# A change to a kernel

A Trainium2 kernel in Tile. Each change is traced through the code before it is run; then its result is given, and at the end why.

## The inputs

From the reference program:

~~~python
D_MODEL = 1024
BATCH = 1
SEQ = 512
DEPTH = 2
HEAD_DIM = 64
A_Q_HEADS = 8
A_KV_HEADS = 2
A_GROUP = A_Q_HEADS // A_KV_HEADS
WINDOW = 128
BLOCK = 128
ROPE_THETA = 500000.0
ROPE_DIM = HEAD_DIM // 4
A_WIDTH = A_Q_HEADS * HEAD_DIM
KV_WIDTH = A_KV_HEADS * HEAD_DIM
B_GROUPS = 8
B_GROUP_DIM = 64
B_WIDTH = B_GROUPS * B_GROUP_DIM
CHUNK = 128
EVEN_IN_WIDTH = A_WIDTH + 2 * KV_WIDTH + 2 * B_WIDTH
EVEN_MIX_WIDTH = A_WIDTH + B_WIDTH
POOL_WINDOWS = (2, 4, 8, 16)
POOL_GROUPS = len(POOL_WINDOWS)
POOL_WIDTH = D_MODEL
POOL_GROUP_DIM = POOL_WIDTH // POOL_GROUPS
MEM_LEN = 256
X_HEADS = 4
X_HEAD_DIM = D_MODEL // X_HEADS
N_EXPERTS = 16
N_EXPERT_GROUPS = 4
EXPERTS_PER_GROUP = N_EXPERTS // N_EXPERT_GROUPS
TOP_K = 2
D_EXPERT = D_MODEL // 2
ALPHA = (2.0 * DEPTH) ** 0.25
BETA = (8.0 * DEPTH) ** -0.25
LN_EPS = 1e-5
kernel_name = "hybrid_swa_sgu_pool_memxattn_groupmoe"
~~~

The reference program's inputs, by name, type and shape:

~~~text
x: float32 [1, 512, 1024]
mem: float32 [1, 256, 1024]
positions: int32 [1, 512]
router_w: float32 [1024, 16]
router_bias: float32 [16]
l0_w_in: float32 [1024, 1792]
l0_sinks: float32 [8]
l0_sgu_ln_g: float32 [512]
l0_sgu_ln_b: float32 [512]
l0_sgu_w: float32 [8, 128, 128]
l0_sgu_b: float32 [8, 128]
l0_w_out: float32 [1024, 1024]
l0_ln1_g: float32 [1024]
l0_ln1_b: float32 [1024]
l0_xq: float32 [1024, 1024]
l0_xkv: float32 [1024, 2048]
l0_xo: float32 [1024, 1024]
l0_ln2_g: float32 [1024]
l0_ln2_b: float32 [1024]
l0_e_gate: float32 [16, 1024, 512]
l0_e_up: float32 [16, 1024, 512]
l0_e_down: float32 [16, 512, 1024]
l0_ln3_g: float32 [1024]
l0_ln3_b: float32 [1024]
l1_w_in: float32 [1024, 1024]
l1_pool_w: float32 [4, 256, 256]
l1_pool_scale: float32 [1024]
l1_w_out: float32 [1024, 1024]
l1_ln1_g: float32 [1024]
l1_ln1_b: float32 [1024]
l1_xq: float32 [1024, 1024]
l1_xkv: float32 [1024, 2048]
l1_xo: float32 [1024, 1024]
l1_ln2_g: float32 [1024]
l1_ln2_b: float32 [1024]
l1_e_gate: float32 [16, 1024, 512]
l1_e_up: float32 [16, 1024, 512]
l1_e_down: float32 [16, 512, 1024]
l1_ln3_g: float32 [1024]
l1_ln3_b: float32 [1024]
~~~

## The kernel

This version passes the check below. Parts that the changes do not touch are left out, as marked.

~~~python
import math
from contextlib import ExitStack
import concourse.bass as bass
import concourse.tile as tile
from concourse import mybir
from concourse._compat import with_exitstack
from concourse.bass import ds
from concourse.masks import make_identity
F32 = mybir.dt.float32
F32R = mybir.dt.float32r
BF = mybir.dt.bfloat16
I32 = mybir.dt.int32
AF = mybir.ActivationFunctionType
ALU = mybir.AluOpType
AX = mybir.AxisListType
ENG = mybir.EngineType
PSUM = bass.MemoryType.PSUM
DRAM = bass.MemoryType.DRAM
D = 1024
KC = D // 128
SEQ = 512
NT = SEQ // 128
MEM = 256
NE = 16
DE = 512
ALPHA = 4.0 ** 0.25
EPS = 1e-5
NEG = -1.0e30
LOW = -3.0e38
SKIP = 8192
UNITS = 44
MM_BANKS = 4
DEPTH = 4
MOE_DEPTH = {"l0_": 25, "l1_": 29}
SHARED = [None, None, False, False]
STAT1 = "VVVA"
BIAS1 = "PPPV"
TURN_AT = 9
V_BEFORE = 1
POOLED = (2,)
PLOOK = 1
NORM_FROM = 4
IN_FLIGHT = 4
GATE_DEPTH = {"l0_": 26, "l1_": 33}
LAST_AHEAD = 1
POOL_W_SPLITS = 2
XO_DEPTH = {"l0_": 18, "l1_": 22}
END_DEPTH = 8
LOOK = 3
MOE_LOOK = 3
SPLIT_AT = 3
ORDER = mybir.DependencyInfo(mybir.DependencyClass.Sync, mybir.DependencyReason.DATA)
INV_FREQ = [1.0, 0.1939227432012558, 0.03760603070259094, 0.007292664609849453,
            0.0014142135623842478, 0.00027424818236552154, 5.3182957344688475e-05,
            1.0313385246263351e-05]
def two_pi_parts():
    parts, rest = [], 2.0 * math.pi
    for _ in range(3):
        m, e = math.frexp(rest)
        p = math.ldexp(math.floor(m * 256.0), e - 8)
        parts.append(p)
        rest -= p
    return parts + [rest]
def dram_rows(ap, n):
    return bass.AP(tensor=ap.tensor, offset=ap.offset, ap=[[0, 128], [1, n]])
@with_exitstack
def kernel_body(ctx: ExitStack, tc: tile.TileContext, I, out, stop=None):
    nc = tc.nc
    pool = lambda name, bufs, **kw: ctx.enter_context(tc.tile_pool(name=name, bufs=bufs, **kw))
    consts = pool("consts", 1)
    units = pool("units", UNITS)
# ... lines 72 to 76 left out
    vec = nc.vector
    mm = nc.tensor.matmul
    transpose = nc.tensor.transpose
    def unit(shape, dt=F32, name="u"):
        return units.tile(shape, dt, name=name, tag="u")
    def mmt(name="mm"):
        return mmp.tile([128, 512], F32, name=name, tag="mm")
    def tpt(name="tp"):
        return tpp.tile([128, 4, 128], F32, name=name, tag="tp")
    def sm(shape, dt=F32, name="sm", bufs=None):
        bufs = bufs or (1 if name[:2] in ("r_", "r4", "r1", "o_") else 2)
        return small.tile(shape, dt, name=name, tag=name, bufs=bufs)
    def tok(t):
        return slice(t * 128, (t + 1) * 128)
    class Stream:
        def __init__(self):
            self.specs, self.span = [], {}
            self.on_pool = set()
            self.raw, self.ready = {}, {}
            self.loaded = self.split = 0
            self.depth, self.look = DEPTH, LOOK
            self.after, self.loads = None, []
            self.limit = self.last_ahead = 1 << 30
        def plan(self, key, w):
            k, n = w.shape
            a = 1024 // n
            first = len(self.specs)
            for i in range(0, k // 128, a):
                self.specs.append((w[i * 128:(i + a) * 128].rearrange("(j p) n -> p j n", p=128), a, n))
            self.span[key] = (first, len(self.specs))
        def pump(self, upto):
            while self.loaded < min(upto, self.limit, len(self.specs)):
                ap, a, n = self.specs[self.loaded]
                raw = unit([128, a, n], name="raw")
                self.last = nc.sync.dma_start(raw, ap)
                self.loads.append(self.last)
                for other in [self.after] + self.loads[-1 - IN_FLIGHT:-IN_FLIGHT]:
                    if other is not None:
                        tc.add_manual_dep(self.last.ins, other.ins.name, ORDER, reason="urgent transfers go first")
                self.after = None
                self.raw[self.loaded] = raw
                self.loaded += 1
        def prepare(self, upto):
            while self.split < min(upto, len(self.specs)):
                i = self.split
                self.pump(i + 1 + self.depth)
                raw = self.raw.pop(i)
                _, a, n = self.specs[i]
                hi = unit([128, a, n], F32R, name="whi")
                first = act(hi, raw, AF.Copy)
                lo = unit([128, a, n], F32R, name="wlo")
                eng = nc.gpsimd if i in self.on_pool else vec
                self.last_split = [first, eng.tensor_sub(lo, raw, hi.bitcast(F32))]
                self.ready[i] = (a, hi, lo)
                self.split += 1
        def take(self, key):
            return Taken(self, *self.span[key])
    class Taken:
        def __init__(self, stream, first, end):
            self.stream, self.first, self.end = stream, first, end
        def __getitem__(self, k):
            st = self.stream
            i = self.first + k // st.specs[self.first][1]
            st.prepare(max(i + 1, min(i + 1 + st.look, st.last_ahead)))
            a, hi, lo = st.ready[i]
            return hi[:, k % a], lo[:, k % a]
    W = Stream()
    halves = lambda key, w, c0=0: [W.plan((key, n), w[:, c0 + n * 512:c0 + (n + 1) * 512]) for n in range(2)]
    def plan():
        w_in = I["l0_w_in"]
        W.plan("q", w_in[:, 0:512])
        W.plan("kv", w_in[:, 512:768])
        W.plan("bv", w_in[:, 1280:1792])
        W.plan("bu", w_in[:, 768:1280])
        halves("l0_k", I["l0_xkv"])
        for p in ("l0_", "l1_"):
            if p == "l1_":
                halves("l1_v", I["l1_xkv"], D)
                W.plan(("w_in", 1), I["l1_w_in"][:, 512:])
                W.plan(("w_in", 0), I["l1_w_in"][:, :512])
                W.plan("pool_w", I["l1_pool_w"].rearrange("g c d -> (g c) d"))
            halves(p + "w_out", I[p + "w_out"])
            halves(p + "xq", I[p + "xq"])
            if p == "l0_":
                halves("l0_v", I["l0_xkv"], D)
            halves(p + "xo", I[p + "xo"])
            if p == "l0_":
                halves("l1_k", I["l1_xkv"])
            wg, wu, wd = I[p + "e_gate"], I[p + "e_up"], I[p + "e_down"]
            W.plan((p, "g", 0), wg[0])
            W.plan((p, "u", 0), wu[0])
            for e in range(NE):
                if e + 1 < NE:
                    W.plan((p, "g", e + 1), wg[e + 1])
                W.plan((p, "d", e), wd[e])
                if e + 1 < NE:
                    W.plan((p, "u", e + 1), wu[e + 1])
    plan()
    first, end = W.span["pool_w"]
    W.on_pool.update(range(first, first + POOL_W_SPLITS))
    ident = consts.tile([128, 128], F32, name="ident")
    make_identity(nc, ident)
    X = []
    for t in range(NT):
        x = consts.tile([128, D], F32, name=f"x{t}")
        nc.sync.dma_start(x, I["x"][0, tok(t)])
        X.append(x)
        W.pump(t + 1)
    half_neg = consts.tile([128, 16], F32, name="half_neg")
    vec.memset(half_neg, -0.5)
    class Split:
        def __init__(self, n=SEQ, name="xT"):
            self.per = 1024 // n
            self.h = [unit([128, self.per, n], F32R, name + "h") for _ in range(KC // self.per)]
            self.l = [unit([128, self.per, n], F32R, name + "l") for _ in range(KC // self.per)]
        def hi(self, k, s=slice(None)):
            return self.h[k // self.per][:, k % self.per, s]
        def lo(self, k, s=slice(None)):
            return self.l[k // self.per][:, k % self.per, s]
    class SplitHalves:
        def __init__(self, name):
            self.h, self.l = ([[unit([128, 4, 256], F32R, name + i) for _ in range(2)] for _ in range(2)] for i in "hl")
        def at(self, part, k, s):
            half, a = s.start // 256, s.start % 256
            return part[half][k // 4][:, k % 4, a:a + s.stop - s.start]
        def hi(self, k, s):
            return self.at(self.h, k, s)
        def lo(self, k, s):
            return self.at(self.l, k, s)
    def split_to(hi, lo, src):
        act(hi, src, AF.Copy)
        vec.tensor_sub(lo, src, hi.bitcast(F32))
    def transpose_split(rows, dst, t, chunks=range(KC)):
        s = tok(t)
        step = min(dst.per, 4)
        for c0 in chunks[::4]:
            tp = tpt()
            for j in range(4):
                transpose(tp[:, j], rows(c0 + j), ident)
            for j in range(0, 4, step):
                i, o = (c0 + j) // dst.per, (c0 + j) % dst.per
                split_to(dst.h[i][:, o:o + step, s], dst.l[i][:, o:o + step, s], tp[:, j:j + step])
    def x_rows(t):
        return lambda c: X[t][:, c * 128:(c + 1) * 128]
    def turn_x(xT, t):
        transpose_split(x_rows(t), xT, t)
        yield
    def mm3(ps, sh, sl, mh, ml, first, last):
        mm(ps, sh, mh, start=first, stop=False)
        mm(ps, sh, ml, start=False, stop=False)
        return mm(ps, sl, mh, start=False, stop=last)
    def rows_together(xT, w, n, evac):
        acc = [mmt() for _ in range(NT)]
        for k in range(KC):
            h, l = w[k]
            for t in range(NT):
                mm3(acc[t][:, :n], xT.hi(k, tok(t)), xT.lo(k, tok(t)), h, l, k == 0, k == KC - 1)
        for t in range(NT):
            evac(t, acc[t][:, :n])
    def rows_of_tile(xT, w, n, t):
        ps = mmt()[:, :n]
        for k in range(KC):
            h, l = w[k]
            mm3(ps, xT.hi(k, tok(t)), xT.lo(k, tok(t)), h, l, k == 0, k == KC - 1)
        return ps
    def cols(xT, w, evac):
        acc = [mmt() for _ in range(4)]
# ... lines 244 to 254 left out
    def all_cols(xT, w, evac, chunks=range(4)):
        acc = {m: mmt() for m in chunks}
        for k in range(KC):
            h, l = w[k]
            for m in chunks:
                s = tok(m)
                mm3(acc[m], h[:, s], l[:, s], xT.hi(k), xT.lo(k), k == 0, k == KC - 1)
        for m in chunks:
            evac(m, acc[m])
    class Norm:
        def __init__(self, g, b):
            self.g = unit([128, D], name="ln_g")
            nc.gpsimd.dma_start(self.g, dram_rows(g, D))
            self.b = unit([128, D], name="ln_b")
            nc.gpsimd.dma_start(self.b, dram_rows(b, D))
            self.st = {}
        def residual(self, t, n, ps):
            xs = X[t][:, n * 512:(n + 1) * 512]
            vec.scalar_tensor_tensor(xs, xs, ALPHA, ps, op0=ALU.mult, op1=ALU.add)
            self.stats_of(t, n, xs)
        def rs_of(self, var, scale=1.0):
            rs = sm([128, 2], name="ln_rs", bufs=4)
            vec.tensor_scalar(rs[:, 0:1], var, scale, EPS, op0=ALU.mult, op1=ALU.add)
            nc.gpsimd.tensor_tensor(rs[:, 1:2], rs[:, 0:1], half_neg[:, 0:1], op=ALU.pow)
            return rs[:, 1:2]
        def stats_of(self, t, n, src):
            if t not in self.st:
                self.st[t] = sm([128, 2, 6], name="ln_st", bufs=5)
            vec.bn_stats(self.st[t][:, n], src)
        def norm(self, t, src=None, on_pool=False):
            mv = sm([128, 2], name="ln_mv", bufs=4)
            vec.bn_aggr(mv, self.st[t])
            self.apply(t, src or [X[t]], mv[:, 0:1], ALU.subtract, self.rs_of(mv[:, 1:2]), on_pool)
        def shared_norm(self, t, src=None, on_pool=False):
            src = src or [X[t]]
            mv = sm([128, 6], name="ln_sums", bufs=4)
            junk = unit([128, D], name="junk")
            c = D // len(src)
            for n, a in enumerate(src):
                act(junk[:, :c], a, AF.Copy, accum_out=mv[:, n:n + 1])
            if len(src) == 2:
                vec.tensor_tensor(mv[:, 0:1], mv[:, 0:1], mv[:, 1:2], op=ALU.add)
            vec.tensor_scalar_mul(mv[:, 2:3], mv[:, 0:1], -1.0 / D)
            for n, a in enumerate(src):
                act(junk[:, :c], a, AF.Square, bias=mv[:, 2:3], accum_out=mv[:, 3 + n:4 + n])
            if len(src) == 2:
                vec.tensor_tensor(mv[:, 3:4], mv[:, 3:4], mv[:, 4:5], op=ALU.add)
            self.apply(t, src, mv[:, 2:3], ALU.add, self.rs_of(mv[:, 3:4], 1.0 / D), on_pool)
        def apply(self, t, src, mean, op, rs, on_pool):
            x, c = X[t], D // len(src)
            for n, a in enumerate(src):
                s = slice(n * c, (n + 1) * c)
                vec.scalar_tensor_tensor(x[:, s], a, mean, self.g[:, s], op0=op, op1=ALU.mult)
            if on_pool:
                act(x, x, AF.Copy, scale=rs)
                nc.gpsimd.tensor_tensor(x, x, self.b, op=ALU.add)
            else:
                vec.scalar_tensor_tensor(x, x, rs, self.b, op0=ALU.mult, op1=ALU.add)
    def project_and_norm(xT, key, ln, then, fill=iter(())):
        rows_together(xT, W.take((key, 0)), 512, lambda t, ps: ln.residual(t, 0, ps))
        w = W.take((key, 1))
        live = []
        def advance():
            for g in list(live):
                if next(g, live) is live:
                    live.remove(g)
        for t in range(NT):
            ln.residual(t, 1, rows_of_tile(xT, w, 512, t))
            ln.norm(t)
            advance()
            live.append(then(t))
        while live:
            next(fill, None)
            advance()
    def mem_split():
        mT = Split(MEM, "memT")
        for t in range(2):
            rows = unit([128, D], name="mem")
            nc.gpsimd.dma_start(rows, I["mem"][0, tok(t)])
            transpose_split(lambda c: rows[:, c * 128:(c + 1) * 128], mT, t)
        return mT
    def mem_keys(key, mT, kT):
        for n in range(2):
            w = W.take((key, n))
            for m in range(4):
                ps = mmt()[:, :MEM]
                s = tok(m)
                for k in range(KC):
                    h, l = w[k]
                    mm3(ps, h[:, s], l[:, s], mT.hi(k), mT.lo(k), k == 0, k == KC - 1)
                act(kT[n][:, m], ps, AF.Copy)
                yield
    def mem_values(key, mT, v):
        for n in range(2):
            w = W.take((key, n))
            for t in range(2):
                act(v[t][:, n * 512:(n + 1) * 512], rows_of_tile(mT, w, 512, t), AF.Copy)
                yield
    def steps(gen, n):
        for _ in range(n):
            next(gen, None)
    def rope_tables():
        pos_i = sm([128, NT], I32, name="pos_i", bufs=1)
        nc.gpsimd.dma_start(pos_i, I["positions"][0].rearrange("(t p) -> p t", p=128))
        pos = sm([128, NT], name="pos", bufs=1)
        vec.tensor_copy(pos, pos_i)
        inv = sm([128, 8], name="inv", bufs=1)
        for j, f in enumerate(INV_FREQ):
            nc.gpsimd.memset(inv[:, j:j + 1], f)
        ang = sm([128, NT, 8], name="ang", bufs=1)
        vec.tensor_tensor(ang, pos[:, :, None].to_broadcast([128, NT, 8]),
                          inv[:, None, :].to_broadcast([128, NT, 8]), op=ALU.mult)
        magic = 12582912.0
        cs = []
        for name, quarter in (("cos", 0.25), ("sin", 0.0)):
            n = sm([128, NT, 8], name="turns")
            vec.tensor_scalar(n, ang, 1.0 / (2.0 * math.pi), quarter, op0=ALU.mult, op1=ALU.add)
            vec.tensor_scalar_add(n, n, magic)
            vec.tensor_scalar_add(n, n, -magic)
            r = sm([128, NT, 8], name="angle")
            src = ang
            for p in two_pi_parts():
                vec.scalar_tensor_tensor(r, n, -p, src, op0=ALU.mult, op1=ALU.add)
                src = r
            if quarter:
                vec.tensor_scalar_add(r, r, math.pi / 2.0)
            vec.tensor_scalar(r, r, 3.1415925, -3.1415925, op0=ALU.min, op1=ALU.max)
            o = consts.tile([128, NT, 2, 8], F32, name=name)
# ... lines 383 to 386 left out
    def even_mixer(xT):
        qr = [unit([128, 2, 512], name="q") for _ in range(2)]
        kv = unit([128, NT, 256], name="kv")
        w = W.take("q")
        W.look = 0
        acc = [mmt() for _ in range(NT)]
        def products(t, i):
            for k in range(2 * i, 2 * i + 2):
                mm3(acc[t], xT.hi(k, tok(t)), xT.lo(k, tok(t)), *w[k], k == 0, k == KC - 1)
        with tc.manual_schedule(engines={ENG.PE, ENG.Activation, ENG.DVE}):
            transpose_split(x_rows(0), xT, 0)
# ... lines 398 to 407 left out
        W.look = LOOK
        for t in range(NT):
            act(qr[t // 2][:, t % 2], acc[t], AF.Copy)
        setup = ExitStack()
        for i in W.last_split:
            setup.enter_context(tc.issue_after(i.ins))
        cos, sin = rope_tables()
        sk8 = consts.tile([128, 8], F32, name="sinks8")
        nc.gpsimd.dma_start(sk8, dram_rows(I["l0_sinks"], 8))
        sk = consts.tile([128, 2, 4], F32, name="sinks")
# ... lines 418 to 422 left out
        mask = consts.tile([128, 256], F32, name="band")
# ... lines 424 to 455 left out
        def scores(b, g):
# ... lines 457 to 459 left out
            S = unit([128, 4, 256], name="S")
# ... lines 461 to 481 left out
        def values(b, g, S, den):
            blocks = [b - 1, b] if b else [b]
            nb = len(blocks)
            PT = unit([128, 4, 2, 128], name="PT")
# ... lines 486 to 505 left out
        def dense():
            for key, dst in (("bv", bv), ("bu", bu)):
                w = W.take(key)
                for t in range(NT):
                    act(dst[t // 2][:, t % 2], rows_of_tile(xT, w, 512, t), AF.Gelu_apprx_tanh)
                    yield
# ... lines 512 to 514 left out
        bs = consts.tile([128, 8], F32, name="sgu_b")
        nc.gpsimd.dma_start(bs, I["l0_sgu_b"].rearrange("g t -> t g"))
        per_group = lambda a: a[:, :, None].to_broadcast([128, 8, 64])
        def gate_norm(t):
# ... lines 519 to 531 left out
            vec.tensor_tensor(v2, v2, gbt[:, 0], op=ALU.mult)
            vec.tensor_tensor(v2, v2, gbt[:, 1], op=ALU.add)
        def gate_mix(t):
            v2, u2 = bv[t // 2][:, t % 2], bu[t // 2][:, t % 2]
            v3 = v2.rearrange("p (g c) -> p g c", g=8)
            ps = mmt()
            for g in range(8):
                mm(ps[:, g * 64:(g + 1) * 64], wsT[:, g], v3[:, g], start=True, stop=True)
            vec.tensor_tensor(v3, ps.rearrange("p (g c) -> p g c", g=8), per_group(bs), op=ALU.add)
            vec.tensor_tensor(u2, u2, v2, op=ALU.mult)
        fill = dense()
        pend = None
        rotate(0)
        for b in range(NT):
            if b + 1 < NT:
                rotate(b + 1)
            for g in range(2):
                s = scores(b, g)
                steps(fill, 1)
                if pend:
                    values(*pend)
# ... lines 553 to 558 left out
        nc.gpsimd.dma_start(ws, I["l0_sgu_w"].rearrange("g t s -> t g s"))
        nc.gpsimd.affine_select(ws, ws, pattern=[[0, 8], [-1, 128]], base=0, channel_multiplier=1,
                                compare_op=ALU.is_ge, fill=0.0)
        wsT = unit([128, 8, 128], name="sgu_wT")
        for q in range(2):
            tp = tpt()
            for j in range(4):
                transpose(tp[:, j], ws[:, 4 * q + j], ident)
            act(wsT[:, 4 * q:4 * q + 4], tp, AF.Copy)
        memT = mem_split()
        mem_kT = [unit([128, 4, MEM], name="mkT") for _ in range(2)]
        fill = mem_keys("l0_k", memT, mem_kT)
        values(*pend)
        mT = Split(name="mixT")
        for t in range(NT):
            gate_mix(t)
            transpose_split(lambda c: mixA[t // 2][:, t % 2, c * 128:(c + 1) * 128], mT, t, range(4))
            steps(fill, 1)
            transpose_split(lambda c: bu[t // 2][:, t % 2, (c - 4) * 128:(c - 3) * 128], mT, t, range(4, 8))
        steps(fill, 9)
        return mT, memT, mem_kT
    def odd_mixer(xT, done):
        inv = consts.tile([128, 16], F32, name="inv_count")
        for j in range(16):
            nc.gpsimd.memset(inv[:, j:j + 1], 1.0 / (j + 1))
        psc = consts.tile([128, KC], F32, name="pool_scale")
        nc.gpsimd.dma_start(psc, I["l1_pool_scale"].rearrange("(c p) -> p c", p=128))
        pT = Split(name="poolT")
        def pooled(g, h):
            win = 2 << g
            src, sh = h, 1
            eng = nc.gpsimd if g in POOLED else vec
            bufs = [unit([128, 2, SEQ], name="sums") for _ in range(min(g + 1, 2))]
            while sh < win:
                d = bufs[0] if src is not bufs[0] else bufs[1]
                eng.tensor_copy(d[:, :, :sh], src[:, :, :sh])
                eng.tensor_tensor(d[:, :, sh:], src[:, :, sh:], src[:, :, :SEQ - sh], op=ALU.add)
                src, sh = d, 2 * sh
            edge = src[:, :, :win - 1]
            vec.tensor_tensor(edge, edge, inv[:, None, :win - 1].to_broadcast([128, 2, win - 1]), op=ALU.mult)
            vec.tensor_tensor(edge, edge, h[:, :, :win - 1], op=ALU.subtract)
            rest = src[:, :, win - 1:]
            vec.scalar_tensor_tensor(rest, rest, 1.0 / win, h[:, :, win - 1:], op0=ALU.mult, op1=ALU.subtract)
            split_to(pT.h[g], pT.l[g], src)
        hT = {g: unit([128, 2, SEQ], name="hT") for g in (2, 3, 0, 1)}
        evac = lambda n: lambda m, ps: act(hT[2 * n + m // 2][:, m % 2], ps, AF.Copy)
        yield from cols(xT, W.take(("w_in", 1)), evac(1))
        W.prepare(W.span[("w_in", 0)][1])
        pooled(3, hT[3])
        pooled(2, hT[2])
        w = W.take(("w_in", 0))
        for g in (1, 0):
            all_cols(xT, w, evac(0), (2 * g, 2 * g + 1))
            pooled(g, hT[g])
        W.look = PLOOK
        w = W.take("pool_w")
        mT = Split(name="mapT")
        for g in (3, 2, 1, 0):
            for m in range(2):
                ps = mmt()
                for k in range(2):
                    h, l = w[2 * g + k]
                    mm3(ps, h[:, tok(m)], l[:, tok(m)], pT.hi(2 * g + k), pT.lo(2 * g + k), k == 0, k == 1)
                c = 2 * g + m
                act(mT.hi(c), ps, AF.Copy, scale=psc[:, c:c + 1])
                vec.scalar_tensor_tensor(mT.lo(c), ps, psc[:, c:c + 1], mT.hi(c).bitcast(F32),
                                         op0=ALU.mult, op1=ALU.subtract)
        W.look = LOOK
        done.append(mT)
    def pair(name):
        return [unit([128, 2, SEQ], F32R, name=name + i) for i in "hl"]
    def halves_of(x, shape, name):
        hi, lo = (unit(shape, F32R, name=name + i) for i in "hl")
        split_to(hi, lo, x)
        return hi, lo
    def queries(xT, key, kT, qT):
        for n in range(2):
            def evac(m, ps):
                hi, lo = qT[2 * n + m // 2]
                split_to(hi[:, m % 2], lo[:, m % 2], ps)
            if n:
                kT[:] = [halves_of(k, [128, 4, MEM], "xk") for k in kT]
                all_cols(xT, W.take((key, n)), evac)
            else:
                qT += [pair("xqT") for _ in range(4)]
                yield from cols(xT, W.take((key, n)), evac)
    def cross_attention(qT, kT, v, fill):
        PT = [pair("xPT") for _ in range(4)]
        def scores(t):
            S = unit([128, 4, MEM], name="xS")
            m = sm([128, 4], name="x_m")
            nm = sm([128, 4], name="x_nm")
            den = sm([128, 2, 4], name="x_den")
            s = tok(t)
            for hp in range(2):
                ps = mmt().rearrange("p (h k) -> p h k", h=2)
                for i in range(2):
                    h = 2 * hp + i
                    for j in range(2):
                        c = 2 * h + j
                        (qh, ql), (kh, kl) = qT[h], kT[c // 4]
                        mm3(ps[:, i], qh[:, j, s], ql[:, j, s], kh[:, c % 4], kl[:, c % 4], j == 0, j == 1)
                hs = slice(2 * hp, 2 * hp + 2)
                vec.tensor_reduce(m[:, hs], ps, axis=AX.X, op=ALU.max)
# ... lines 663 to 671 left out
        def turn(t, S):
            for hp in range(2):
                tp = tpt()
                for i in range(2):
                    for k in range(2):
                        transpose(tp[:, 2 * i + k], S[:, 2 * hp + i, k * 128:(k + 1) * 128], ident)
                for i in range(2):
                    hi, lo = PT[2 * hp + i]
                    split_to(hi[:, :, tok(t)], lo[:, :, tok(t)], tp[:, 2 * i:2 * i + 2])
        oT = SplitHalves("oT")
        def mix(half):
            ts = slice(half * 256, half * 256 + 256)
            for c in range(KC):
                h, j = c // 2, c % 2
                s = slice(c * 128, (c + 1) * 128)
                ps = mmt()[:, :256]
                for k in range(2):
                    mm3(ps, vs[k][0][:, s], vs[k][1][:, s], PT[h][0][:, k, ts], PT[h][1][:, k, ts], k == 0, k == 1)
                split_to(oT.hi(c, ts), oT.lo(c, ts), ps)
# ... lines 691 to 705 left out
    class Tables:
        def __init__(self):
            self.w = consts.tile([128, KC, NE], F32, name="router_w")
            nc.gpsimd.dma_start(self.w, I["router_w"].rearrange("(k p) e -> p k e", p=128))
            self.b = consts.tile([128, NE], F32, name="router_b")
            nc.gpsimd.dma_start(self.b, dram_rows(I["router_bias"], NE))
            small_ints = dict(allow_small_or_imprecise_dtypes=True)
            self.slot = consts.tile([128, 128], F32, name="slot")
            nc.gpsimd.iota(self.slot, pattern=[[1, 128]], base=1, channel_multiplier=0, **small_ints)
            self.desc = consts.tile([128, NE], F32, name="desc")
            nc.gpsimd.iota(self.desc, pattern=[[-1, NE]], base=NE, channel_multiplier=0, **small_ints)
            self.ones = consts.tile([128, 128], BF, name="ones_b")
            nc.gpsimd.memset(self.ones, 1.0)
            self.upto = consts.tile([128, 128], BF, name="upto")
            nc.gpsimd.affine_select(self.upto, self.ones, pattern=[[1, 128]], base=0, channel_multiplier=-1,
                                    compare_op=ALU.is_ge, fill=0.0)
            self.tok = consts.tile([128, NT, NE, 5], BF, name="tokv")
            f = consts.tile([128, 2, NT], F32, name="tokf")
# ... lines 724 to 727 left out
    class Router:
        def __init__(self, p, tb):
            self.p, self.tb = p, tb
            self.x_dram = dram.tile([SEQ, D], F32, name=p + "x")
            self.y_dram = dram.tile([SEQ, D], F32, name=p + "y")
            self.lg = sm([128, NT, NE], name="r_lg")
            self.idx = sm([128, NE], I32, name="r_idx")
            self.ws = sm([128, NE], name="r_ws")
            self.mk = sm([128, NT, NE], BF, name="r_mk")
            self.pos = sm([128, NT, NE], name="r_pos")
# ... lines 738 to 810 left out
        def weights(self):
            tt = vec.tensor_tensor
            wt, den = self.ex, sm([128, NT], name="r4_den")
            tt(wt, wt, self.mk, op=ALU.mult)
            vec.tensor_reduce(den, wt, axis=AX.X, op=ALU.add)
            vec.reciprocal(den, den)
            tt(wt, wt, den[:, :, None].to_broadcast([128, NT, NE]), op=ALU.mult)
            for i in range(3):
                part = self.tb.tok[:, :, :, 2 + i]
                vec.tensor_copy(part, wt)
                if i < 2:
                    tt(wt, wt, part, op=ALU.subtract)
        def largest(self):
            tot = tpt("tot")[:, 0, :NE]
            for t in range(NT):
                mm(tot, self.tb.ones, self.mk[:, t], start=t == 0, stop=t == NT - 1)
            most = sm([128, 1], name="r_most")
            vec.tensor_reduce(most, tot, axis=AX.X, op=ALU.max)
            self.most = sm([128, 1], I32, name="r_mosti")
            vec.tensor_copy(self.most, most)
        def one_hot(self, pos):
            oh = sm([128, NT, 128], BF, name="r_oh", bufs=2)
            vec.tensor_tensor(oh, self.tb.slot[:, None, :].to_broadcast([128, NT, 128]),
                              pos.to_broadcast([128, NT, 128]), op=ALU.is_equal)
            return oh
        def slots_to_tokens(self, e):
            oh = unit([128, NT, 128], name="oh")
            vec.tensor_tensor(oh, self.tb.slot[:, None, :].to_broadcast([128, NT, 128]),
                              self.pos[:, :, e:e + 1].to_broadcast([128, NT, 128]), op=ALU.is_equal)
            tp = tpt()
            for t in range(NT):
                transpose(tp[:, t], oh[:, t], ident)
            back = unit([128, NT, 128], F32R, name="back")
            act(back, tp, AF.Copy)
            return back
        def sums(self, ps, oh, table, a, b):
            for t in range(NT):
                mm(ps[:, a:b], oh[:, t], table[:, t, a:b], start=t == 0, stop=t == NT - 1)
        def set_rows(self, idx, ps):
            row = sm([128, NE], name="r_row")[:, :idx.shape[1]]
            vec.tensor_reduce(row, ps[:, :, 0:2], axis=AX.X, op=ALU.add)
            vec.tensor_scalar_add(idx, row, float(SKIP))
        def set_weights(self, ws, ps):
            vec.tensor_reduce(ws, ps[:, :, 2:5], axis=AX.X, op=ALU.add)
        def index(self, es, between=None):
            n = len(es)
            s = slice(es[0], es[0] + n)
            ps = tpt("idx").rearrange("p a b -> p (a b)")[:, :8 * n].rearrange("p (e c) -> p e c", c=8)
            ohs = []
            for i, e in enumerate(es):
                ohs.append(self.one_hot(self.pos[:, :, e:e + 1]))
                self.sums(ps[:, i], ohs[-1], self.tb.tok[:, :, e], 0, 2 if between else 5)
            self.set_rows(self.idx[:, s], ps)
            if between:
                between()
                for i, e in enumerate(es):
                    self.sums(ps[:, i], ohs[i], self.tb.tok[:, :, e], 2, 5)
            self.set_weights(self.ws[:, s], ps)
        def fetch(self, xg, idx):
            return nc.gpsimd.indirect_dma_start(
                out=xg, out_offset=None, in_=self.x_dram[:],
                in_offset=bass.IndirectOffsetOnAxis(ap=idx, axis=0), bounds_check=SEQ - 1, oob_is_err=False)
        def store(self, ye, idx):
            return nc.gpsimd.indirect_dma_start(
                out=self.y_dram[:], out_offset=bass.IndirectOffsetOnAxis(ap=idx, axis=0),
                in_=ye, in_offset=None, bounds_check=SEQ - 1, oob_is_err=False, compute_op=ALU.add)
    def expert_rows(w, xT, between=None):
        ps = mmt()
        for k in range(KC):
            mm3(ps, xT.hi(k), xT.lo(k), *w[k], k == 0, k == KC - 1)
            if k == SPLIT_AT and between:
                between()
        return ps
    def moe(r, before_gate, keep):
        p, tb = r.p, r.tb
        groups = {0: [0], 1: [1], 2: [2], 3: [3, 4], 5: [5, 6, 7], 8: list(range(8, 16))}
        def fetch(e):
            if e < NE:
                return r.fetch(X[e % NT], r.idx[:, e:e + 1])
        def turned(e):
            xT = Split(128, "xgT")
            transpose_split(lambda c: X[e % NT][:, c * 128:(c + 1) * 128], xT, 0)
            return xT
        def second():
            W.after = fetch(1)
            r.weights()
            r.largest()
        def begin():
            fetch(0)
            r.index(groups[1], second)
        W.pump(W.split + GATE_DEPTH[p])
        r.index(groups[0], begin)
        xT = turned(0)
        before_gate()
        if p == "l0_":
            W.limit = W.span[("l1_v", 1)][1]
        g_ps = expert_rows(W.take((p, "g", 0)), xT)
        r.index(groups[2])
        fetch(2)
        u_ps = expert_rows(W.take((p, "u", 0)), xT)
        nxt = turned(1)
        for e in range(NE):
            W.depth = max(MOE_DEPTH[p] - e, END_DEPTH)
            if e == NE - 1 and not keep:
                ln = Norm(I[p + "ln3_g"], I[p + "ln3_b"])
            if e == TURN_AT and keep:
                r.back = r.slots_to_tokens(NE - 1)
            h = unit([128, DE], name="h")
            act(h, g_ps, AF.Silu)
            mul = vec.tensor_tensor(h, h, u_ps, op=ALU.mult)
            hT = unit([128, 2, 4, 128], F32R, name="hT")
            def turn_h():
                tp = tpt()
                for j in range(4):
                    transpose(tp[:, j], h[:, j * 128:(j + 1) * 128], ident)
                split_to(hT[:, 0], hT[:, 1], tp)
            if e + 1 < NE:
                g_ps = expert_rows(W.take((p, "g", e + 1)), nxt, turn_h)
            else:
                W.last_ahead = 1 << 30
                turn_h()
            w = W.take((p, "d", e))
            acc = [mmt() for _ in range(2)]
            half = lambda n: slice(n * 512, (n + 1) * 512)
            scale = r.ws[:, e:e + 1]
            def product(n, k):
                return mm3(acc[n], hT[:, 0, k], hT[:, 1, k], w[k][0][:, half(n)], w[k][1][:, half(n)], k == 0, k == 3)
            if e + 1 < NE or not keep:
                ye = unit([128, D], name="ye")
# ... lines 940 to 942 left out
                for n in range(2):
                    if n and e == NE - 1:
                        vec.tensor_scalar_mul(ye[:, half(n)], acc[n], scale)
                    else:
                        ev = act(ye[:, half(n)], acc[n], AF.Copy, scale=scale)
                st = r.store(ye, r.idx[:, e:e + 1])
                r.last = [mul, end, ev, st]
                if e == NE - 1:
                    W.after = st
                if e == NE - 2 and keep:
                    ln = Norm(I[p + "ln3_g"], I[p + "ln3_b"])
                    for t in range(NT):
                        nc.gpsimd.dma_start(X[t], r.y_dram[tok(t)])
            else:
                r.yh, r.yl = (unit([128, 2, 512], F32R, name="ye" + i) for i in "hl")
                for n in range(2):
                    for k in range(4):
                        end = product(n, k)
                    ev = act(r.yh[:, n], acc[n], AF.Copy, scale=scale)
                    lo = vec.scalar_tensor_tensor(r.yl[:, n], acc[n], scale, r.yh[:, n].bitcast(F32),
                                                  op0=ALU.mult, op1=ALU.subtract)
                r.last = [mul, end, ev, lo, st]
            if e + 1 < NE:
                if e + 3 in groups:
# ... lines 967 to 970 left out
                def turn_x():
                    nonlocal nxt
                    nxt = turned(e + 2)
# ... lines 974 to 976 left out
        return ln
    def overflow(r, keep):
        p, tb = r.p, r.tb
        wg, wu, wd = I[p + "e_gate"], I[p + "e_up"], I[p + "e_down"]
        with ExitStack() as after:
            for i in [W.last] + r.last:
                after.enter_context(tc.issue_after(i.ins))
            most = nc.values_load(r.most[0:1, 0:1], min_val=0, max_val=SEQ,
                                  skip_runtime_bounds_check_because="a count of tokens")
        with tc.If(most > 128):
            with tc.For_i(1, NT, 1):
                vec.tensor_scalar_add(r.pos, r.pos, -128.0)
                with tc.For_i(0, NE, 1) as e:
                    oh = r.one_hot(r.pos[:, :, ds(e, 1)])
                    tv = sm([128, NT, 5], BF, name="o_tv")
                    vec.tensor_copy(tv, tb.tok[:, :, ds(e, 1)].rearrange("p t e c -> p t (e c)"))
                    ps = tpt("idx")[:, 0, :5]
                    r.sums(ps, oh, tv, 0, 5)
                    idx = sm([128, 1], I32, name="o_idx")
# ... lines 996 to 999 left out
                    r.fetch(xg, idx)
                    xT = unit([128, KC, 128], name="rxT")
                    for q in range(2):
                        tp = tpt()
                        for j in range(4):
                            transpose(tp[:, j], xg[:, (4 * q + j) * 128:(4 * q + j + 1) * 128], ident)
                        act(xT[:, 4 * q:4 * q + 4], tp, AF.Copy)
                    acc = []
                    for w in (wg, wu):
                        ps = mmt()
                        for i in range(4):
                            raw = unit([128, 2, 512], name="raw")
                            nc.sync.dma_start(raw, w[ds(e, 1), i * 256:(i + 1) * 256].rearrange(
                                "e (j p) n -> p (e j) n", p=128))
                            for j in range(2):
                                k = 2 * i + j
                                mm(ps, xT[:, k], raw[:, j], start=k == 0, stop=k == KC - 1)
                        acc.append(ps)
                    h = unit([128, DE], name="h")
                    act(h, acc[0], AF.Silu)
                    vec.tensor_tensor(h, h, acc[1], op=ALU.mult)
                    hT = unit([128, 4, 128], name="hT")
                    tp = tpt()
                    for j in range(4):
                        transpose(tp[:, j], h[:, j * 128:(j + 1) * 128], ident)
                    act(hT, tp, AF.Copy)
                    ye = unit([128, D], name="ye")
                    acc = [mmt() for _ in range(2)]
                    for k in range(4):
                        raw = unit([128, D], name="raw")
                        nc.sync.dma_start(raw, wd[ds(e, 1), k * 128:(k + 1) * 128].rearrange("e p n -> p (e n)"))
                        for n in range(2):
                            mm(acc[n], hT[:, k], raw[:, n * 512:(n + 1) * 512], start=k == 0, stop=k == 3)
                    for n in range(2):
                        act(ye[:, n * 512:(n + 1) * 512], acc[n], AF.Copy, scale=ws)
                    r.store(ye, idx)
            if keep:
                for t in range(NT):
                    nc.sync.dma_start(X[t], r.y_dram[tok(t)])
    def combine(r, ln, then):
        for t in range(NT):
            W.after = nc.scalar.dma_start(X[t], r.y_dram[tok(t)])
        W.limit = len(W.specs)
        for t in range(NT):
            if SHARED[t] is None:
                for n in range(2):
                    ln.stats_of(t, n, X[t][:, n * 512:(n + 1) * 512])
                ln.norm(t)
            else:
                ln.shared_norm(t)
            then(t)
    def combine_last(r, ln):
        for t in range(NT):
            ps = [tpt().rearrange("p a b -> p (a b)") for _ in range(2)] if t < 2 else [mmt() for _ in range(2)]
            for n in range(2):
                mm(ps[n], ident, X[t][:, n * 512:(n + 1) * 512], start=True, stop=False)
                mm(ps[n], r.back[:, t], r.yh[:, n], start=False, stop=False)
                mm(ps[n], r.back[:, t], r.yl[:, n], start=False, stop=True)
            if STAT1[t] == "V":
                for n in range(2):
                    ln.stats_of(t, n, ps[n])
                ln.norm(t, ps, BIAS1[t] == "P")
            else:
                ln.shared_norm(t, ps, BIAS1[t] == "P")
            nc.sync.dma_start(out[0, tok(t)], X[t])
    def finish():
        for t in range(NT):
            nc.sync.dma_start(out[0, tok(t)], X[t])
    def norm(p, i):
        return Norm(I[f"{p}ln{i}_g"], I[f"{p}ln{i}_b"])
    xT = Split()
    tb = None
    for layer in range(2):
        p = f"l{layer}_"
        if layer == 0:
            mT, memT, kT = even_mixer(xT)
            v = [unit([128, D], name="v") for _ in range(2)]
            vfill = mem_values("l0_v", memT, v)
        else:
            steps(mix, 9)
            mT = mixed[0]
        ln = norm(p, 1)
        x1T = Split(name="x1T")
        qT = []
        ask = queries(x1T, p + "xq", kT, qT)
        project_and_norm(mT, p + "w_out", ln, lambda t: turn_x(x1T, t), ask)
        steps(ask, 9)
        if stop == p + "ln1":
            return finish()
        oT = cross_attention(qT, kT, v, vfill)
        ln = norm(p, 2)
        if layer == 0:
            tb = Tables()
        r = Router(p, tb)
        W.depth = XO_DEPTH[p]
        kfill = iter(())
        if layer == 0:
            kT = [unit([128, 4, MEM], name="mkT") for _ in range(2)]
            kfill = mem_keys("l1_k", memT, kT)
        project_and_norm(oT, p + "xo", ln, r.tile_in, kfill)
        if stop == p + "ln2":
            return finish()
        W.depth, W.look = MOE_DEPTH[p], MOE_LOOK
        if layer == 0:
            ln = moe(r, lambda: steps(kfill, 9), False)
            v = [unit([128, D], name="v") for _ in range(2)]
            vfill = mem_values("l1_v", memT, v)
        else:
            ln = moe(r, lambda: None, True)
        W.depth, W.look = DEPTH, LOOK
        if layer == 0:
            steps(vfill, V_BEFORE)
            overflow(r, False)
            xT = Split()
            mixed = []
            mix = odd_mixer(xT, mixed)
            def then(t):
                transpose_split(x_rows(t), xT, t)
                if t == 1:
                    steps(vfill, 9)
                    steps(mix, 1)
            combine(r, ln, then)
            if stop == p + "ln3":
                return finish()
        else:
            overflow(r, True)
            combine_last(r, ln)
_INS = ["x", "mem", "positions", "router_w", "router_bias",
        "l0_w_in", "l0_sinks", "l0_sgu_ln_g", "l0_sgu_ln_b", "l0_sgu_w", "l0_sgu_b", "l0_w_out",
        "l0_ln1_g", "l0_ln1_b", "l0_xq", "l0_xkv", "l0_xo", "l0_ln2_g", "l0_ln2_b",
        "l0_e_gate", "l0_e_up", "l0_e_down", "l0_ln3_g", "l0_ln3_b",
        "l1_w_in", "l1_pool_w", "l1_pool_scale", "l1_w_out",
        "l1_ln1_g", "l1_ln1_b", "l1_xq", "l1_xkv", "l1_xo", "l1_ln2_g", "l1_ln2_b",
        "l1_e_gate", "l1_e_up", "l1_e_down", "l1_ln3_g", "l1_ln3_b"]
_OUTS = [((1, 512, 1024), 'float32')]
def kernel(**inputs):
    import numpy as _np
    import concourse.bacc as _bacc
    import concourse.tile as _tile
    from concourse import mybir as _mybir
    from concourse.bass_utils import run_bass_kernel_spmd as _run
    nc = _bacc.Bacc("TRN2", target_bir_lowering=False, num_devices=1)
    arrays, args = {}, {}
    for name in _INS:
        a = _np.ascontiguousarray(inputs[name])
        arrays[f"in_{name}_dram"] = a
        args[name] = nc.dram_tensor(f"in_{name}_dram", a.shape, _mybir.dt.from_np(a.dtype), kind="ExternalInput").ap()
    outs = []
    for i, (shape, dtype) in enumerate(_OUTS):
        dt = _mybir.dt.from_np(_np.dtype(dtype))
        outs.append(nc.dram_tensor(f"out_{i}_dram", shape, dt, kind="ExternalOutput").ap())
    with _tile.TileContext(nc) as tc:
        kernel_body(tc, args, outs[0])
    r = _run(nc, [arrays], core_ids=[0])
    got = tuple(r.results[0][f"out_{i}_dram"] for i in range(len(_OUTS)))
    return got[0]
~~~

## The check

Each version is built for the chip and then run in the instruction-level simulator with its race detector on. The run must end, and the outputs must be finite and agree with the reference within bounds. A version can fail by a data race, a semaphore race, a deadlock, NaN or inf, wrong values, a read of memory that it has not written, or a refusal by the build. The simulator fills memory that was never written with NaN and refuses most reads of bytes that still belong to an earlier tile. Tile gives a tile its slot at its first write; tiles of one tag take their slots in the order in which the code first writes them, while other ready work may be reordered; a deadlock over slots is found when the kernel is built. The race detector takes semaphore waits and drains, with what follows from them, as order. Queue order serves between TensorE's matmuls and transposes, except in the row-tile case below; on another engine it does not order a compute instruction's write after an earlier compute instruction's read, whatever the distance. It also counts as data races, when nothing orders them, two engines on one PSUM bank and 32-partition quadrant, reads included; two matmuls from different row tiles of one tiling mode into one bank and quadrant; and two Pool instructions in which different Q7 cores both read or both write the same 16 partitions, the cores being counted from each operand's start partition. A wait on an engine's compute instruction covers its earlier compute instructions. Most reads of SBUF or PSUM bytes last written under another tensor's name are refused, padding included.

## Change 1, to the kernel above

~~~diff
--- before.py
+++ after.py
@@ -151,9 +151,10 @@
         halves("l0_k", I["l0_xkv"])
         for p in ("l0_", "l1_"):
             if p == "l1_":
-                halves("l1_v", I["l1_xkv"], D)
+                W.plan(("l1_v", 0), I["l1_xkv"][:, D:D + 512])
                 W.plan(("w_in", 1), I["l1_w_in"][:, 512:])
                 W.plan(("w_in", 0), I["l1_w_in"][:, :512])
+                W.plan(("l1_v", 1), I["l1_xkv"][:, D + 512:])
                 W.plan("pool_w", I["l1_pool_w"].rearrange("g c d -> (g c) d"))
             halves(p + "w_out", I[p + "w_out"])
             halves(p + "xq", I[p + "xq"])
@@ -350,6 +351,19 @@
             for t in range(2):
                 act(v[t][:, n * 512:(n + 1) * 512], rows_of_tile(mT, w, 512, t), AF.Copy)
                 yield
+    def mem_values_late(key, mT, v):
+        w = W.take((key, 0))
+        for t in range(2):
+            act(v[t][:, :512], rows_of_tile(mT, w, 512, t), AF.Copy)
+            yield
+        w = W.take((key, 1))
+        acc = [mmt() for _ in range(2)]
+        for k in range(KC):
+            for t in range(2):
+                mm3(acc[t], mT.hi(k, tok(t)), mT.lo(k, tok(t)), *w[k], k == 0, k == KC - 1)
+        for t in range(2):
+            act(v[t][:, 512:], acc[t], AF.Copy)
+        yield
     def steps(gen, n):
         for _ in range(n):
             next(gen, None)
@@ -577,7 +591,7 @@
             transpose_split(lambda c: bu[t // 2][:, t % 2, (c - 4) * 128:(c - 3) * 128], mT, t, range(4, 8))
         steps(fill, 9)
         return mT, memT, mem_kT
-    def odd_mixer(xT, done):
+    def odd_mixer(xT, done, fill):
         inv = consts.tile([128, 16], F32, name="inv_count")
         for j in range(16):
             nc.gpsimd.memset(inv[:, j:j + 1], 1.0 / (j + 1))
@@ -610,6 +624,7 @@
         for g in (1, 0):
             all_cols(xT, w, evac(0), (2 * g, 2 * g + 1))
             pooled(g, hT[g])
+        steps(fill, 9)
         W.look = PLOOK
         w = W.take("pool_w")
         mT = Split(name="mapT")
@@ -899,11 +914,11 @@
             fetch(0)
             r.index(groups[1], second)
         W.pump(W.split + GATE_DEPTH[p])
+        if p == "l0_":
+            W.limit = W.span[("w_in", 1)][1]
         r.index(groups[0], begin)
         xT = turned(0)
         before_gate()
-        if p == "l0_":
-            W.limit = W.span[("l1_v", 1)][1]
         g_ps = expert_rows(W.take((p, "g", 0)), xT)
         r.index(groups[2])
         fetch(2)
@@ -1036,18 +1051,27 @@
             if keep:
                 for t in range(NT):
                     nc.sync.dma_start(X[t], r.y_dram[tok(t)])
-    def combine(r, ln, then):
+    def combine(r, ln, then, fill):
         for t in range(NT):
-            W.after = nc.scalar.dma_start(X[t], r.y_dram[tok(t)])
-        W.limit = len(W.specs)
-        for t in range(NT):
+            ps = [tpt().rearrange("p a b -> p (a b)") for _ in range(2)]
+            for n in range(2):
+                mm(ps[n], r.back[:, t], r.yh[:, n], start=True, stop=False)
+                mm(ps[n], r.back[:, t], r.yl[:, n], start=False, stop=True)
+            for n in range(2):
+                xs = X[t][:, n * 512:(n + 1) * 512]
+                vec.tensor_tensor(xs, xs, ps[n], op=ALU.add)
+                if SHARED[t] is None:
+                    ln.stats_of(t, n, xs)
             if SHARED[t] is None:
-                for n in range(2):
-                    ln.stats_of(t, n, X[t][:, n * 512:(n + 1) * 512])
                 ln.norm(t)
             else:
                 ln.shared_norm(t)
-            then(t)
+            if t == 1:
+                steps(fill, 1)
+                then(0)
+                then(1)
+            elif t > 1:
+                then(t)
     def combine_last(r, ln):
         for t in range(NT):
             ps = [tpt().rearrange("p a b -> p (a b)") for _ in range(2)] if t < 2 else [mmt() for _ in range(2)]
@@ -1101,24 +1125,25 @@
             return finish()
         W.depth, W.look = MOE_DEPTH[p], MOE_LOOK
         if layer == 0:
-            ln = moe(r, lambda: steps(kfill, 9), False)
+            ln = moe(r, lambda: steps(kfill, 9), True)
             v = [unit([128, D], name="v") for _ in range(2)]
-            vfill = mem_values("l1_v", memT, v)
+            vfill = mem_values_late("l1_v", memT, v)
         else:
             ln = moe(r, lambda: None, True)
         W.depth, W.look = DEPTH, LOOK
         if layer == 0:
             steps(vfill, V_BEFORE)
-            overflow(r, False)
+            overflow(r, True)
             xT = Split()
             mixed = []
-            mix = odd_mixer(xT, mixed)
+            mix = odd_mixer(xT, mixed, vfill)
             def then(t):
                 transpose_split(x_rows(t), xT, t)
                 if t == 1:
-                    steps(vfill, 9)
                     steps(mix, 1)
-            combine(r, ln, then)
+            W.last_ahead = W.limit
+            combine(r, ln, then, vfill)
+            W.last_ahead, W.limit = 1 << 30, len(W.specs)
             if stop == p + "ln3":
                 return finish()
         else:
~~~

### Trace

1. The hunks.
- `plan`: layer 1 order becomes `("l1_v",0)`, `("w_in",1)`, `("w_in",0)`, `("l1_v",1)`, `pool_w`. Touches `W.span` and tag `u`.
- `mem_values_late`: new. Half 0 runs tile by tile; half 1 uses two `mm` tiles at once. Writes `v`, reads `memT`.
- `odd_mixer`: takes `fill`; `steps(fill, 9)` comes before `pool_w`.
- `moe`: `W.limit` is set earlier, to the end of `("w_in",1)`.
- `combine`: the reload of `X` and the limit reset go. It adds two `tp` tiles per t, matmuls on `r.back`, `r.yh`, `r.yl`, an add into `X[t]`, and a new order of `then`.
- Main: layer 0 runs with `keep` True; `W.last_ahead` and `W.limit` are set around `combine`.

2. Spec numbers, relative to the end E of layer 0's experts. A 1024×512 weight has `a = 2`, so 4 specs. `pool_w` is 1024×256 with `a = 4`, so 2 specs, which matches `POOL_W_SPLITS`. `("l1_v",0)` is E..E+3, `("w_in",1)` E+4..E+7, `("w_in",0)` E+8..E+11, `("l1_v",1)` E+12..E+15, `pool_w` E+16..E+17. The limit is E+8, the same number as before the change.

3. Does the earlier limit bite? It now precedes `r.index(groups[0])` and `kfill`, whose specs lie about 160 below E. It has no effect there.

4. Does `prepare` pop a spec that the limit kept from loading? `self.raw.pop(i)` fails for i ≥ E+8.
- Expert 15's `d` is E-4..E-1 (`a = 1`) with look 3: the last index gives `prepare(E+3)`.
- After `moe`, look is 3 and `last_ahead` is `1 << 30`. `steps(vfill, 1)`: k=6 gives i=E+3 and `prepare(E+7)`, so at most spec E+6 is popped.
- In `combine`, `last_ahead = E+8`. `steps(fill, 1)` again gives E+7.
- `steps(mix, 1)` in `then(1)` enters `cols` on `("w_in",1)`: for i up to E+7, `max(i+1, min(i+4, E+8))` is at most E+8, so spec E+7 is the last popped.
- The position of the `yield` in `cols` is left out. `project_and_norm` uses the same generator as a stepwise fill, and any index of this weight stays within the cap.
- Both values are reset before `steps(mix, 9)`, where `W.prepare(W.span[("w_in", 0)][1])` asks for E+12.

5. Generator count. `mem_values_late` yields three times. Step one (`V_BEFORE`) writes `v[0][:, :512]`; the step in `combine` writes `v[1][:, :512]`; `steps(fill, 9)` in `odd_mixer` writes both `[:, 512:]` halves and exhausts it. All 1024 columns of both tiles are written before layer 1's `cross_attention`. `W.ready` is never popped, so the second tile finds specs E..E+3. Consumption follows plan order.

6. PSUM in half 1. `acc` holds two `mm` tiles of [128,512] fp32, one bank each, each with `start` at k=0 and its own group. `mT.hi(k, tok(t))` with `per = 4` and t in 0, 1 stays within 256 columns. `all_cols` has evacuated its tiles by then, so 2 of 4 slots are enough.

7. `keep` in layer 0. At e=9, `r.back` is written by `act(back, tp, AF.Copy)`. At e=14, after `r.store`, `ln` is built and `X[t]` is loaded from `r.y_dram`, which Tile orders after the stores by the tile's history.
- Is `X` still needed as a gather buffer? Expert 15's rows sit in `X[3]`, and `turned(e + 2)` reads them at e=13, before the reload. The fetch guard is `if e < NE`.
- At e=15 the else branch writes `r.yh[:, n]` and `r.yl[:, n]` for n=0, 1, with `st` left from e=14.
- The initial content of `y_dram` comes from `tile_in`, which is left out. `combine_last` and the old `combine` both treat `y_dram` as the full pre-norm sum apart from the kept expert.

8. The overflow. `r.pos` is decremented inside the `If`, but `r.back` was built at e=9 from the original `pos`, for slots 1..128. Overflow tokens of expert 15 are stored to `y_dram`, and `if keep:` reloads `X` inside the `If`. So `X` holds everything except expert 15's first 128 slots on either path.

9. Values in `combine`. `ps[n] = back[:, t].T @ (yh[:, n] + yl[:, n])`, contraction over 128 slots, output [128 tokens, 512]. Then `xs = xs + ps[n]`. That equals the sum in `combine_last`, with the identity matmul replaced by a vector add.
- Unused slots: `back` is 0 there and `yh` must be finite. The gather buffers are `X` tiles with finite earlier data, and `scale` is a one-hot sum that gives 0.
- Both operands are F32R, the start partition is 0, and the output is one bank.
- `vec.tensor_tensor(xs, xs, ps[n])` has one PSUM input, the limit that the Trainium skill, PSUM — Partial Sum Buffer, sets for VectorE.
- `ln.norm(t)` and `shared_norm(t)` default to `[X[t]]`, which now holds the sum. For t=0, 1 the stats follow each add.

10. `tp` slots. Each t holds two `tp` tiles. The size of `tpp` is left out. Even so, `ps[0]`'s reader depends only on its own two matmuls and `X[t]`, so `ps[1]` can wait for a slot without a cycle. The transposes of `then` are written after both adds in code order. Only TensorE and then VectorE touch each `ps` tile, serialized by Tile's dependency.

11. `mm` slots. Old order: `vfill` finished, then `cols` took 4 `mm` tiles and held them over the rest of `combine`. New order at t=1: `steps(fill, 1)` takes one tile and evacuates it with `act`; then `then(1)` opens `cols` with 4. For t=2, 3 `combine` uses `tpt` only, so no fifth `mm` tile is asked for while four are open. `cols` needs tokens of tiles 0 and 1 first, and `then(0)` precedes `then(1)`.

12. Removed waits. `W.after = st` at e=15 and the `W.after` of the reloads go. These were priority edges on weight loads into fresh tiles and guarded no data.

13. Tag `u`, 44 slots, counted at the end of `steps(mix, 1)`.
- Long-lived: `memT` 4 (now until `steps(fill, 9)`), `kT` 2, `v` 2, `ln` 2, `back` 1, `yh`/`yl` 2, `xT` 4, `w_in` 1 splits 8. That is 25. Raws are capped by the limit, and `junk` is transient.
- At the `If`: 13 long-lived without `xT` and `w_in`, plus splits E..E+6 (14), plus raw E+7: 28. The body needs a few units at a time out of the 16 left.
- In `odd_mixer` before the fill: `memT` 4, `kT` 2, `v` 2, `xT` 4, `hT` 4, `pT` up to 8, `sums` 2 to 4, `w_in` 0 splits 8. That is about 36, less `hT[3]` and `hT[2]` once pooled. Look-ahead splits E+12..E+14 add 6 and raws up to E+17 add a few.
- That peak is near 44. `hT[3]`, `hT[2]` and their `sums` are released by readers written earlier, and `pT` for groups 1, 0 is written late. At the look-ahead in the g=1 pass the count is 12 + `hT[1]` 1 + `pT` 4 + 8 + 6 + raws 3 = 34.
- At e=14, 15: depth 11 and 10 raws, capped at E+8, plus about 25 others, below 44.

14. Weighing. No fault follows from the printed lines. The riskiest new access is a pop past spec E+7 under the limit, closed by `W.last_ahead = W.limit`. Next is pressure on tag `u`, which counts under 44 and would show as a build deadlock. The forecast is a pass.

Verdict before the run: it passes the check (chance of passing: 77 in 100).

### Result

The version passed the check. It also gave the right result on a Trainium2 chip.

## Why change 1 passed

A near version deadlocked:

~~~text
DeadlockException: Deadlock detected!
Tile xg_7032 (needed by I-6991, BassTileConditionalBlock from kernel.py::999) is waiting for a slot of tag 'u' of pool 'units' (bufs=44); only 32 of that tag's slots are held (by back_5795, ln_b_6820, ln_g_6818, memTh_1308, memTh_1309, memTl_1310, memTl_1311, mkT_3104, mkT_3105, raw_6839, raw_6882, raw_6888, raw_6897, raw_6906, raw_6915, v_6940, whi_6899, whi_6908, whi_6917, whi_6943, whi_6953, whi_6963, whi_6973, wlo_6901, wlo_6910, wlo_6919, wlo_6945, wlo_6955, wlo_6965, wlo_6975, yeh_6876, yel_6877), but this control-flow block can't start until as many are free as its body uses.
[cut]
~~~

From that version to this one:

~~~diff
--- before.py
+++ after.py
@@ -915,4 +915,6 @@
             r.index(groups[1], second)
         W.pump(W.split + GATE_DEPTH[p])
+        if p == "l0_":
+            W.limit = W.span[("w_in", 1)][1]
         r.index(groups[0], begin)
         xT = turned(0)
@@ -1140,5 +1142,7 @@
                 if t == 1:
                     steps(mix, 1)
+            W.last_ahead = W.limit
             combine(r, ln, then, vfill)
+            W.last_ahead, W.limit = 1 << 30, len(W.specs)
             if stop == p + "ln3":
                 return finish()
~~~

The tight place is the `tc.If(most > 128)` block of layer 0's `overflow`. The rule comes from the message: the block cannot start until as many `u` slots are free as its body uses.

Let E be the end of layer 0's expert specs. At e=15 `W.depth` is 10, and the last `d` index splits spec E+2, so `pump` is asked for E+13. `steps(vfill, V_BEFORE)` then splits up to E+6. Without a limit, raws E+7..E+12 stay loaded: the six `raw` tiles in the message. With `back` 1, `ln` 2, `memT` 4, `mkT` 2, `v` 1, 7 `whi`, 7 `wlo`, `yeh` and `yel`, that makes 32 held and 12 free, too few.

`W.limit = W.span[("w_in", 1)][1]` stops loading at E+8. Only raw E+7 remains: 27 held, 17 free. The body creates `xg`, `rxT`, 8 `raw`, `h`, `hT`, `ye` and 4 `raw`, 17 tiles in all. The two runs place the need between 13 and 17; if every tile counts, which is likely, no slot is spare.

`W.last_ahead = W.limit` keeps `prepare` in `combine` from popping a spec the limit left unloaded (not run without it). The line after `combine` lifts both caps.

The trace in hindsight. Step 13 decided it, with the limit capping the raws, but it misjudged the margin and step 14 ranked it second.
- Step 13, "13 long-lived": 12, since `v[1]` has no slot before its first write; the message lists one `v`. So 27 held, not "28", and 17 free, not "16 left".
- Step 13, "needs a few units at a time": 12 free deadlocked; the body creates 17 tiles.
- Step 13, "`xT` 4": `Split()` makes 4 `h` and 4 `l` tiles, so 8. "25" is then 29, "about 36" about 40, and "34" is 39, since depth 4 also leaves four raws (E+15..E+18), not "raws 3". All stay under 44.
- Step 3, "about 160 below E": 16 experts × 12 specs = 192, so `l1_k` lies 193 to 200 below.

Steps 4, 7, 10 and 11 rested on left-out lines (`cols`, `tile_in`, the size of `tpp`); the pass settles those doubts and the `odd_mixer` peak.

To carry over. When a change keeps more tiles of a tag alive across a `tc.If` block, or moves a prefetch cap, count the slots held at the block's entry, prefetched tiles included and unwritten tiles excluded. Where the body uses at most `bufs` tiles of that tag, compare the free slots with every one of them that holds no slot yet.
